# A change to a kernel

A Trainium2 kernel in raw Bass. Each change is traced through the code before it is run; then its result is given, and at the end why.

## The inputs

From the reference program:

~~~python
D_MODEL = 1024
BATCH = 1
SEQ = 256
DEPTH = 2
GRID_W = 64
CTX_LEN = 256
N_HEADS = 8
Q_LORA = 256
KV_LORA = 128
QK_NOPE = 64
QK_ROPE = 32
V_HEAD = 64
ATT_WIDTH = N_HEADS * V_HEAD
ATT_SCALE = (QK_NOPE + QK_ROPE) ** -0.5
ROPE_BASE = 10000.0
Q_BLOCK = 128
FOURIER_WIDTH = 256
POOL_WINDOWS = (2, 4, 8, 16)
POOL_GROUP = 64
POOL_WIDTH = POOL_GROUP * len(POOL_WINDOWS)
N_BRANCH = 3
IN_WIDTH = Q_LORA + KV_LORA + QK_ROPE + FOURIER_WIDTH + POOL_WIDTH + N_BRANCH * D_MODEL
SPLITS = (Q_LORA, Q_LORA + KV_LORA, Q_LORA + KV_LORA + QK_ROPE,
          Q_LORA + KV_LORA + QK_ROPE + FOURIER_WIDTH,
          Q_LORA + KV_LORA + QK_ROPE + FOURIER_WIDTH + POOL_WIDTH)
PEER_HEADS = 8
N_KEYS = 128
N_EXPERTS = N_KEYS * N_KEYS
PEER_QDIM = 256
PEER_TOPK = 16
TOKEN_BLOCK = 128
EPS = 1e-6
DEPTH_2 = 1
HEAD_DIM = 64
ATT_WIDTH_2 = D_MODEL // 2
RWKV_WIDTH = D_MODEL - ATT_WIDTH_2
ATT_HEADS = ATT_WIDTH_2 // HEAD_DIM
RWKV_HEADS = RWKV_WIDTH // HEAD_DIM
AAA_LORA = 64
def setup_inputs(seed=0):
    out = dict(first_inputs(seed))
    for name, value in second_inputs(seed + 1).items():
        if name != "x":
            out[name + "_2"] = value
    return out
def setup_inputs(seed=0):
    import zlib
    import numpy as np
    out = dict(_drawn_inputs(seed))
    spreads = {}
    factors = {'ctx': 3.729,
     'b_mod': 3.685,
     'norm1_g': 5.989,
     'norm2_g': 4.273,
     'b_gate': 8.0,
     'q_norm_g': 8.0,
     'kv_norm_g': 8.0,
     'pool_scale': 7.913,
     'final_g': 2.793,
     'norm1_g_2': 4.937,
     'q_norm_g_2': 8.0,
     'k_norm_g_2': 8.0,
     'w_decay_up_2': 7.856,
     'k_k_2': 5.664,
     'k_a_2': 4.375,
     'lnx_g_2': 8.0,
     'lnx_b_2': 33.274,
     'norm2_g_2': 8.0,
     'peer_w_query_2': 3.573,
     'peer_sub_keys1_2': 3.729,
     'peer_sub_keys2_2': 3.695,
     'peer_u_2': 4.027,
     'peer_v_2': 3.595}
    for name, (base, spread) in spreads.items():
        noise = np.random.default_rng([zlib.crc32(name.encode()), seed]).standard_normal(out[name].shape)
        drawn = base * np.exp(spread * noise) if base else spread * noise
        out[name] = __import__('jax').numpy.asarray(drawn.astype(out[name].dtype))
    for name, factor in factors.items():
        out[name] = (out[name] * factor).astype(out[name].dtype)
    return out
~~~

## The kernel

This version passes the check below. Parts that the changes do not touch are left out, as marked.

~~~python
import math
import numpy as np
import concourse.bass as bass
import concourse.mybir as mybir
from contextlib import ExitStack
F32 = mybir.dt.float32
U32 = mybir.dt.uint32
I32 = mybir.dt.int32
ALU = mybir.AluOpType
ACT = mybir.ActivationFunctionType
AX = mybir.AxisListType.X
M, AD, SU = ALU.mult, ALU.add, ALU.subtract
D = 1024
# ... lines 14 to 18 left out
def const_tables():
# ... lines 20 to 55 left out
    sel = np.zeros((4, 128, 128))
# ... lines 57 to 85 left out
class Mem:
    def __init__(self, arena, *ranges):
        self.arena, self.free = arena, [list(r) for r in ranges]
    def __call__(self, *shape, dt=F32):
        n = int(np.prod(shape))
        for r in self.free:
            if r[1] - r[0] >= n:
                a0 = r[0]
                r[0] += n
                break
        else:
            raise ValueError(f"no room for {shape}: {self.free}")
        a = self.arena[:, a0:a0 + n]
        if dt is not F32:
            a = a.bitcast(dt)
        names = "abcd"[:len(shape)]
        if len(shape) > 1:
            a = a.rearrange(f"p ({' '.join(names)}) -> p {' '.join(names)}", **{c: s for c, s in zip(names[1:], shape[1:])})
        return a
class Walk:
    def __init__(self, e, K):
        self.e, self.K, self.S = e, K, K.S
        self.got, self.put, self.known, self.latest, self.before = {}, {}, {}, None, None
        self.uses = [0] * 8
        self.rings = {k: Ring(v) for k, v in RINGS.items()}
# ... lines 111 to 114 left out
        self.rows, self.units = 0, 0
        self.base, self.shared = 0, 0
        self.halves_in = 0
    def wait_ge(self, sem, value):
        if value > self.known.get(sem.name, 0):
            self.e.wait_ge(sem, value)
            self.known[sem.name] = value
# ... lines 122 to 124 left out
    def inc(self, sem, n=1):
        self.put[sem.name] = self.put.get(sem.name, 0) + n
        self.before, self.latest = self.latest, (sem, self.put[sem.name])
        return sem, n
# ... lines 129 to 135 left out
        self.K.marks[name] = self.latest
    def bank(self, ring=None):
        ring = ring or self.ring
        i = ring.ids[ring.turn % len(ring.ids)]
        ring.turn += 1
        self.uses[i] += 1
        return Bank(i, self.uses[i], self.K.psum[:, 512 * i:512 * i + 512])
    def vacant(self, b):
        return self.S.free[b.i], b.n - 1
    def full(self, b):
        return self.S.full[b.i], b.n
    def drained(self, b):
        return self.S.free[b.i], b.n
    def fill(self, b):
        self.before, self.latest = self.latest, (self.S.full[b.i], b.n)
        return self.S.full[b.i], 1
    def drain(self, b):
        self.before, self.latest = self.latest, (self.S.free[b.i], b.n)
        return self.S.free[b.i], 1
# ... lines 155 to 164 left out
    def weave(self, front, back, rate, rings=("front", "back"), slots=(None, None), done=()):
        ring, slot = self.ring, self.slot
        done, owed, hold, steps, left = set(done), 0.0, 0, 0, True
        def unit():
            self.cost = 1.0
            self.ring = self.rings[rings[1]]
            self.slot = self.slots[slots[1]] if slots[1] else slot
            return next(back, "end")
        need = None
        while True:
            self.ring = self.rings[rings[0]]
            self.slot = self.slots[slots[0]] if slots[0] else slot
            need = next(front, "end")
            if need == "end":
                break
            steps += 1
            owed = min(owed + (rate(steps) if callable(rate) else rate), 8.0)
            while left and ((need and need not in done) or (owed >= 1.0 and steps >= hold)):
                said = unit()
                owed -= self.cost
                self.units += 1
                if said == "end":
                    left = False
                elif said:
                    if said[0] == "after":
                        hold = said[1]
                    else:
                        done.update(said[1:])
            assert not need or need in done or not left, need
        while left:
            left = unit() != "end"
            self.units += 1
        self.ring, self.slot = ring, slot
# ... lines 198 to 202 left out
        for _ in stage:
# ... lines 204 to 222 left out
    def units_of(self, n):
        for _ in range(n):
            yield
# ... lines 226 to 310 left out
    def second_norm(self, t):
        yield from self.units_of(4)
    def z_block(self, t, j):
        yield from self.units_of(2)
    def shift(self, j):
        yield
    def second_rows(self):
        pass
    def attend2(self):
# ... lines 320 to 331 stand in the diff
        pass
    def main(self):
        K, A, NB = self.K, self.K.A, self.K.NB
        GR, BG, BCR, GR2 = K.GR, K.BG, K.BCR, K.GR2
        area = lambda *ranges: Mem(K.arena, *ranges)
# ... lines 337 to 339 left out
        def temps(mem):
            return dict(qt=mem(768), kt=mem(768), kvt=mem(1024), junk=mem(256), rt=mem(3, 128), CQ=mem(2, 128), CK=mem(128))
        def peer_top(mem):
            m = dict(SV=mem(16, 16), SI=mem(16, 16, dt=U32), SF=mem(16, 16), tmp=mem(4, 128), CA=mem(8, 256),
# ... lines 344 to 469 left out
        self.weave(x_second(), self.modhalf(K.H2R, vectors), 0.65, rings=("five", "few"), slots=("two", "third"))
# ... lines 471 to 493 left out
        self.weave(self.gather([0, 1], tables, gelu, [(1, 0, 5), (1, 0, 5)]), queries_then_second(queries), RATE1, done=done)
        self.folded(6)
        self.fence()
        self.slot, self.ring = self.slots["three"], self.rings["wide"]
        self.run(self.second_norm(1))
        for n, j in enumerate(blocks):
# ... lines 500 to 505 left out
        self.second_there()
        def recur_and_first():
            yield from self.recur()
# ... lines 509 to 521 stand in the diff
        self.fence()
        self.ring = self.rings["wide"]
        self.run(self.project(2, 0, K.HT2, area((BG, NB))(512)))
# ... lines 525 to 529 left out
        self.slot, self.ring = self.slots["two"], self.rings["back"]
# ... lines 531 to 540 left out
def heads(a, n=64):
    return a.rearrange("p (h n) -> p h n", n=n)
def eight(a):
    return a.unsqueeze(2).to_broadcast([128, 8, 64])
# ... lines 545 to 548 left out
def groups(a):
    return a.rearrange("p (g h v) -> p g h v", g=2, h=4)
def pairs(a):
    return a.rearrange("p g h v -> p (g h v)")
def part(w, d, c, g):
    return w[64 * d:64 * d + 64, c, 4 * g:4 * g + 4, :].rearrange("p h s -> p (h s)")
def v4(a):
    return a.rearrange("p (h c s) -> p h c s", h=4, c=4)
def at4(w, t, hf):
    return w[:, 4 * t:4 * t + 4, 4 * hf:4 * hf + 4, :].rearrange("p c h s -> p h c s")
# ... lines 559 to 564 stand in the diff
        self.e.tensor_tensor(o, a, b, op).then_inc(*(inc or self.inc(self.S.vec)))
    def ts(self, o, a, s1, s2, op0, op1, inc=None, free=False):
        if not free:
            self.follow(inc)
        if s2 is None:
# ... lines 570 to 572 left out
    def stt(self, o, a, s, b, op0, op1, inc=None, free=False, accum=None):
# ... lines 574 to 576 left out
    def copy(self, o, a, inc=None):
        self.follow(inc)
        self.e.tensor_copy(o, a).then_inc(*(inc or self.inc(self.S.vec)))
    def red(self, o, a, op, inc=None):
        self.follow(inc)
        self.e.tensor_reduce(o, a, AX, op).then_inc(*(inc or self.inc(self.S.vec)))
    def recip(self, o, a, inc=None):
        self.follow(inc)
        self.e.reciprocal(o, a).then_inc(*(inc or self.inc(self.S.vec)))
    def memset(self, o, v, inc=None):
# ... lines 587 to 592 left out
        K, S = self.K, self.S
# ... lines 594 to 596 left out
        self.tt(K.svb, K.svb, K.cv, M, inc=self.inc(S.silu))
# ... lines 598 to 601 left out
        K, S = self.K, self.S
# ... lines 603 to 608 left out
    def modcols(self, at, cols, j):
        b = self.bank()
        self.wait_ge(*self.full(b))
        self.copy(cols[:, 8 * j:8 * j + 8], b.ap[:, 0:8], inc=self.drain(b))
        yield
    def affine(self, cols, who, HT):
        K = self.K
# ... lines 616 to 621 left out
    def modvec(self, l, at, js):
        K, S = self.K, self.S
        m = 2 if l < 2 else 1
        for j in js:
# ... lines 626 to 629 left out
            self.wait_ge(*self.full(b))
# ... lines 631 to 635 left out
            self.tt(md, b.ap[0:m, :], bias, AD, inc=self.drain(b))
            self.mark(("bias", l, j))
            yield
    def modhalf(self, at, vectors):
        K, S = self.K, self.S
        m = 2 if vectors[0][0] < 2 else 1
        md = K.arena[0:m, at + 1024:at + 1536]
        def finish(n, b):
            self.wait_ge(*self.full(b))
# ... lines 645 to 648 left out
            self.tt(md, b.ap[0:m, :], K.arena[0:m, at + 512 * (n % 2):at + 512 * (n % 2) + 512], AD, inc=self.drain(b))
# ... lines 650 to 665 left out
        S = self.S
# ... lines 667 to 671 left out
        K, S = self.K, self.S
# ... lines 673 to 688 left out
    def tok_major(self, l, c0, n, dst, HTs):
        self.load()
        for i in range(2 * len(HTs)):
            b = self.bank()
            if i % 2 == 0:
                self.wait_ge(*self.full(b))
                self.copy(dst(i), b.ap[:, 0:n], inc=self.drain(b))
# ... lines 696 to 699 left out
        K = self.K
# ... lines 701 to 709 left out
        self.tt(x2, r[2], r[0], AD, inc=turned and self.inc(turned))
    def latents(self, l, m, t, z, QT, KT, VV):
        K, S = self.K, self.S
# ... lines 713 to 727 left out
    def turns(self, l, m, t, z, QT, KT, VV):
        S, n = self.S, t % 2
# ... lines 730 to 736 left out
        if KT is not None:
            kr = z[:, 384:416]
# ... lines 739 to 748 left out
    def attend(self, nk, bufs, QT, kvs, AT):
        K, S = self.K, self.S
# ... lines 751 to 753 left out
        for s in range(19):
# ... lines 755 to 764 left out
            if 2 <= s < 18:
                bt = self.bank(second)
# ... lines 767 to 783 left out
        K = self.K
# ... lines 785 to 852 left out
        S = self.S
# ... lines 854 to 860 left out
    def top16(self, v, ix, src, tmp, b=None):
        e, S, n = self.e, self.S, len(v)
        self.wait_ge(*self.own())
        step = [None] * n
# ... lines 865 to 889 left out
        K, S = self.K, self.S
# ... lines 891 to 932 left out
        K, S = self.K, self.S
# ... lines 934 to 977 left out
        K, S = self.K, self.S
# ... lines 979 to 989 left out
        K, S = self.K, self.S
# ... lines 991 to 1004 left out
        K, S = self.K, self.S
        x, h, rs = K.XR[:, t, :], K.H2[:, t, :], K.small[:, t:t + 1]
        self.norm_scale(rs, D)
        self.stt(x, x, rs, K.final_g, M, M, inc=self.inc(S.final_x))
# ... lines 1009 to 1011 left out
        self.tt(h, h, self.sh, AD, inc=self.inc(S.modulated))
# ... lines 1013 to 1025 left out
    def shift(self, j):
        K = self.K
        n, o = (512, 512 * j) if j < 6 else (256, 3072)
        r = slice(o - 1536, o - 1536 + n)
        banks = [self.bank() for _ in range(4)]
        self.wait_ge(*self.full(banks[3]))
        for t in range(2):
            z, a, c = K.Z2[:, t, o:o + n], K.QN[:, 0:n], K.KN[:, 0:n]
            bp, bn = banks[2 * t], banks[2 * t + 1]
            self.tt(a, bp.ap[:, 0:n], K.MU[:, 0, r], M, inc=self.drain(bp))
            self.tt(c, bn.ap[:, 0:n], K.MU[:, 1, r], M, inc=self.drain(bn))
# ... lines 1037 to 1040 left out
    def attend2(self):
        K, S = self.K, self.S
        ss, mx, nm, rs = K.small[:, 0:8], K.small[:, 8:16], K.small[:, 16:24], K.small[:, 24:32]
        rows = K.rows2
        for t in range(2):
            for c0, dst, g in ((0, K.QN, "q_norm_g_2"), (512, K.KN, "k_norm_g_2")):
# ... lines 1047 to 1057 left out
                self.wait_ge(*self.full(b))
                yield
        inner, out = Ring(self.ring.ids[:-1]), Ring(self.ring.ids[-1:])
        def scores(t, h):
# ... lines 1062 to 1067 left out
            self.wait_ge(*self.full(b))
            self.stt(bi, b.ap[:, 0:256], 0.125, bi, M, AD, inc=self.drain(b))
# ... lines 1070 to 1078 left out
        for t in range(2):
# ... lines 1080 to 1085 left out
            self.wait_ge(*self.full(ab))
            self.wait_ge(S.prob2, 8 * t + 8)
            self.recip(rs, rs)
            self.tt(heads(K.MIX[:, t, 0:512]), heads(ab.ap), eight(rs), M, inc=self.drain(ab))
            yield
    def recur(self):
        K, S = self.K, self.S
        rows, s8, s8b = K.rows2, K.small[:, 40:48], K.small[:, 48:56]
        for t in range(2):
# ... lines 1095 to 1098 left out
            for d in range(2):
                yield
                b = self.bank()
                self.wait_ge(*self.full(b))
                self.tt(K.E_[d], b.ap, rows["w_decay0_2"][:, 512 * d:512 * d + 512], AD, inc=self.drain(b))
                b = self.bank()
                self.wait_ge(*self.full(b))
                self.tt(K.A_[d], b.ap, rows["a_gate0_2"][:, 512 * d:512 * d + 512], AD, inc=self.drain(b))
# ... lines 1107 to 1130 left out
            for hf in range(2):
# ... lines 1132 to 1136 left out
                for dst, f in ((K.AL, v4(K.T2)), (K.BE, v4(K.T1)), (K.KA, v4(K.T1)), (K.RO, at4(K.PI, t, hf))):
                    b = self.bank()
                    yield
                    self.wait_ge(*self.full(b))
                    self.tt(at4(dst, t, hf), f, v4(b.ap), M, inc=self.drain(b))
# ... lines 1142 to 1172 stand in the diff
            self.wait_ge(*self.full(b))
            self.tt(Q, Q, units4(b.ap), AD, inc=self.drain(b))
            self.bank()
            yield
        self.bank()
        self.bank()
        for ci in range(2):
            b = self.bank()
            self.wait_ge(*self.full(b))
            self.tt(q["ve"][:, 2 * ci:2 * ci + 2, :].rearrange("p g (h v) -> p g h v", h=4), groups(b.ap), K.hb4, M, inc=self.drain(b))
        yield
        b = self.bank()
# ... lines 1185 to 1191 stand in the diff
        yield
    def steps(self, bf, bt):
        K, S = self.K, self.S
        for ci in range(2):
            for d in range(2):
# ... lines 1197 to 1213 stand in the diff
        for t in range(2):
            self.wait_ge((S.summed0, S.summed1)[t], 1)
            y = K.psum[:, 512 * (6 + t):512 * (6 + t) + 512]
            self.red(s8, heads(y), AD)
            self.ts(s8, s8, 1.0 / 64, None, M, None)
            self.tt(heads(K.S2), heads(y), eight(s8), SU)
            self.tt(K.S1, K.S2, K.S2, M)
            self.red(s8, heads(K.S1), AD)
# ... lines 1222 to 1224 left out
            self.tt(heads(K.S2), heads(K.S2), eight(s8), M)
# ... lines 1226 to 1232 left out
class Tensor(Walk):
    zs, rows_of, latent_of = {}, {}, {}
    def mm(self, o, l, r, start, stop):
        return self.e.matmul(o, l, r, start=start, stop=stop)
    def turn4(self, b, src, fill=True):
        n = len(src)
        for i, (o, x) in enumerate(src):
            ins = self.e.transpose(o, x, self.K.ident)
            if i == n - 1 and fill:
                ins.then_inc(*self.fill(b))
# ... lines 1243 to 1253 left out
    def total(self, l, b, parts):
# ... lines 1255 to 1258 left out
        self.mm(c.ap[0:m, :], self.K.quad[:, c0:c0 + m], parts, True, True).then_inc(*self.fill(c))
        return c
    def modvec(self, l, at, js):
        K = self.K
        for j in js:
# ... lines 1264 to 1268 left out
            self.quarters(b, w, range(8), True).then_inc(*self.fill(b))
# ... lines 1270 to 1273 left out
    def modhalf(self, at, vectors):
        K, S = self.K, self.S
        parts = K.arena[:, at + 1536:at + 2048]
        last = None
        for l, j in vectors:
            b = self.bank()
            self.wait_ge(*self.vacant(b))
            for half in range(2):
# ... lines 1282 to 1285 left out
                i.then_inc(*(self.fill(b) if half else self.inc(S.half_read)))
# ... lines 1287 to 1297 left out
        K, S = self.K, self.S
# ... lines 1299 to 1304 left out
    def modcols(self, at, cols, j):
        K = self.K
# ... lines 1307 to 1312 left out
        ins.then_inc(*self.fill(b))
        yield
    def modulate(self, l, g, i0, who, HT):
        K, S = self.K, self.S
# ... lines 1317 to 1327 left out
    def tok_major(self, l, c0, n, dst, HTs):
# ... lines 1329 to 1331 left out
        for i in range(2 * len(HTs)):
# ... lines 1333 to 1337 left out
            ins.then_inc(*self.fill(b))
# ... lines 1339 to 1350 left out
        S = self.S
# ... lines 1352 to 1359 left out
    def products(self, l, m, t, z, QT, KT, VV):
        sq = self.sq
        if QT is not None:
            self.wait_ge(*self.drained(self.latent_of[0]))
            for j in range(2):
# ... lines 1365 to 1368 left out
                i.then_inc(*self.fill(bj))
# ... lines 1370 to 1379 left out
        S = self.S
# ... lines 1381 to 1399 left out
    def attend(self, nk, bufs, QT, kvs, AT):
        PT, PB = bufs
        first, second, out = self.attend_rings()
        made = {}
        for s in range(19):
# ... lines 1405 to 1427 left out
            if 2 <= s < 18:
                was = bt if s > 2 else None
                bt = self.bank(second)
# ... lines 1431 to 1441 left out
        K, sq = self.K, self.sq
# ... lines 1443 to 1535 left out
        S = self.S
# ... lines 1537 to 1553 left out
    def peer_first(self, l, t, QA, blk):
        K = self.K
# ... lines 1556 to 1562 left out
        ins.then_inc(*self.fill(b))
        yield
        for _ in range(5):
# ... lines 1566 to 1568 left out
        for _ in range(ha, hb, 4):
            for _ in range(5):
                yield
        for _ in range(6):
# ... lines 1573 to 1579 left out
        K, S = self.K, self.S
# ... lines 1581 to 1603 left out
        for _ in range(3):
            self.row()
    def second_norm(self, t):
        K, S = self.K, self.S
# ... lines 1608 to 1616 left out
    def z_block(self, t, j):
        K = self.K
# ... lines 1619 to 1629 left out
        ins.then_inc(*self.fill(b))
# ... lines 1631 to 1633 left out
    def shift(self, j):
        K = self.K
        n, o = (512, 512 * j) if j < 6 else (256, 3072)
        self.wait_ge(*self.drained(self.zs[1, j]))
        for t in range(2):
            z, other = K.Z2[:, t, o:o + n], K.Z2[:, 1 - t, o:o + n]
# ... lines 1640 to 1644 left out
            ins.then_inc(*self.fill(bp))
# ... lines 1646 to 1649 left out
            ins.then_inc(*self.fill(bn))
        yield
    def attend2(self):
        K, S = self.K, self.S
# ... lines 1654 to 1663 left out
        def scores(t, h):
            b = self.bank(inner)
            self.wait_ge(*self.vacant(b))
            self.mm(b.ap[:, 0:256], K.QT2[0:64, h, 128 * t:128 * t + 128], K.KT2[0:64, h, :], True, True).then_inc(*self.fill(b))
# ... lines 1668 to 1670 left out
        def values(t, h, ab):
# ... lines 1672 to 1680 left out
            if h == 7:
                ins.then_inc(*self.fill(ab))
# ... lines 1683 to 1692 left out
    def recur(self):
        K, S = self.K, self.S
        for t in range(2):
# ... lines 1696 to 1703 left out
            self.mm(b.ap, K.LTT[:, 2, :], K.LW[:, 4, :], True, True).then_inc(*self.fill(b))
            for d in range(2):
                yield
                for i in (0, 1):
                    b = self.bank()
                    self.wait_ge(*self.vacant(b))
                    self.mm(b.ap, K.LTT[0:64, i, :], K.LW[0:64, 2 * i + d, :], True, True).then_inc(*self.fill(b))
            yield
            yield
            self.wait_ge(*self.next(S.decayed, 2))
            for hf in range(2):
# ... lines 1715 to 1723 stand in the diff
                if hf == 0:
                    self.wait_ge(*self.next(S.keys_made))
                for n, src in enumerate((K.KK, K.KKA, K.KD, K.RR)):
                    b = self.bank()
                    self.wait_ge(*self.vacant(b))
                    if n == 3 and hf == 0:
# ... lines 1730 to 1748 stand in the diff
            for n in range(4):
                i = self.mm(b.ap[rows, 128 * n:128 * n + 128], l[:, n, :], r[:, n, :], True, True)
            i.then_inc(*self.fill(b))
            return b
        def turned(w):
            b = self.bank()
            self.wait_ge(*self.vacant(b))
# ... lines 1756 to 1777 stand in the diff
        for l, bl in ((L2, None), (L4, None), (L8, b7)):
            if bl:
                self.wait_ge(*self.drained(bl))
            bq = prod(l, Q)
            bt = turned(rows_.pop())
            yield
            self.wait_ge(*self.drained(bq))
        bx = prod(LO, Q)
        by = self.bank()
        self.wait_ge(*self.vacant(by))
        self.turn4(by, [(by.ap[:, 128 * n:128 * n + 128], Q[:, n, :]) for n in range(4)])
        for c in chunks:
            b = self.bank()
            self.wait_ge(*self.vacant(b))
            self.mm(b.ap, K.selT[:, c % 4, :], K.Z2[:, c // 4, 2560:3072], True, True).then_inc(*self.fill(b))
        yield
        self.wait_ge(*self.drained(bx))
        self.wait_ge(*self.drained(by))
        bq = prod(M2, L2)
# ... lines 1797 to 1863 stand in the diff
            self.wait_ge(*self.next(S.mixed))
            for j in range(2):
# ... lines 1866 to 1869 left out
class Scalar(Walk):
    def act(self, o, i, f, inc=None, scale=1.0, bias=0.0, accum=None, free=False):
# ... lines 1872 to 1874 left out
    def evict(self, b, o, i, scale=1.0):
        self.wait_ge(*self.full(b))
        self.act(o, i, ACT.Copy, scale=scale, inc=self.drain(b))
    def fence(self):
        K, S = self.K, self.S
        self.act(K.token_s, K.token_s2, ACT.Copy, inc=self.inc(S.fence_scalar))
# ... lines 1881 to 1895 left out
        K, S = self.K, self.S
# ... lines 1897 to 1903 left out
        self.act(K.svb, K.cv, ACT.Sigmoid, inc=self.inc(S.silu_sig))
        self.wait_ge(*self.next(S.x_in, 16 * 5))
    def tables(self):
        K, S = self.K, self.S
# ... lines 1908 to 1912 left out
        K, S = self.K, self.S
# ... lines 1914 to 1922 left out
        K, S = self.K, self.S
# ... lines 1924 to 1938 left out
    def modhalf(self, at, vectors):
        K, S = self.K, self.S
# ... lines 1941 to 1945 left out
        def store(n, b):
# ... lines 1947 to 1949 left out
            self.e.dma_start(K.modd[2 * l:2 * l + m, 512 * j:512 * j + 512], K.arena[0:m, at + 1024:at + 1536]).then_inc(*self.inc(S.mod_out[n % 2], 16))
# ... lines 1951 to 1970 left out
        S = self.S
        self.act(junk, x, ACT.Square, accum=o, inc=self.inc(S.norm_squares))
        self.wait_ge(*self.next(S.norm_mean))
        self.act(o, o, ACT.Sqrt, inc=self.inc(S.norm_root))
# ... lines 1975 to 1980 left out
        K, S = self.K, self.S
# ... lines 1982 to 1999 left out
    def latents(self, l, m, t, z, QT, KT, VV):
        K = self.K
        parts = ([(0, 256, 24, 2)] if QT is not None else []) + ([(256, 128, 26, 1)] if KT is not None else [])
        for c0, w, col, nk in parts:
            self.norm_scale(z[:, c0:c0 + w], K.small[:, 8 + c0 // 256:9 + c0 // 256], m["junk"][:, 0:w])
            b = self.bank()
            self.wait_ge(*self.full(b))
            for k in range(nk):
                o = m["CQ"][:, k, :] if nk == 2 else m["CK"]
                self.act(o, b.ap[:, 128 * k:128 * k + 128], ACT.Copy, scale=K.cols2[:, l, col + k:col + k + 1],
                         inc=self.drain(b) if k == nk - 1 else None)
# ... lines 2011 to 2025 left out
    def attend(self, nk, bufs, QT, kvs, AT):
        K, S = self.K, self.S
# ... lines 2028 to 2031 left out
        for s in range(19):
# ... lines 2033 to 2042 left out
            if 2 <= s < 18:
                bt = self.bank(second)
# ... lines 2045 to 2073 left out
        K = self.K
# ... lines 2075 to 2116 left out
        for _ in range(6):
            yield
    def peer_pick(self, t, ha, hb):
        K, S = self.K, self.S
        for _ in range(1 + 5 * len(range(ha, hb, 4)) + 6):
# ... lines 2122 to 2124 left out
        self.act(gt, gt, ACT.Exp, inc=self.inc(S.gate_exp))
# ... lines 2126 to 2131 left out
        K, S = self.K, self.S
# ... lines 2133 to 2162 left out
        K, S = self.K, self.S
# ... lines 2164 to 2170 left out
        K, S = self.K, self.S
# ... lines 2172 to 2189 left out
        for _ in range(4):
# ... lines 2191 to 2193 left out
        K, S = self.K, self.S
# ... lines 2195 to 2226 left out
    def recur(self):
        K, S = self.K, self.S
        s8 = K.small[:, 40:48]
        for t in range(2):
# ... lines 2231 to 2235 left out
            self.wait_ge(*self.full(b))
            self.act(K.LTT[0:64, 0:2, :], b.ap[0:64, 0:256].rearrange("p (a n) -> p a n", n=128), ACT.Copy)
            self.act(K.LTT[:, 2, :], b.ap[:, 256:384], ACT.Copy, inc=self.drain(b))
# ... lines 2239 to 2253 left out
            for hf in range(2):
                b = self.bank()
                self.wait_ge(*self.full(b))
                if hf:
                    self.wait_ge(*self.drained(used))
                self.act(at4(K.PI, t, hf), v4(b.ap), ACT.Exp, scale=-CE)
                self.act(K.T1, b.ap, ACT.Exp, scale=CE, inc=self.drain(b))
                yield
                b = self.bank()
                self.wait_ge(*self.full(b))
                self.act(K.T2, b.ap, ACT.Exp, scale=-CE, inc=self.drain(b))
                yield
# ... lines 2266 to 2271 stand in the diff
        q = K.PD[bf][d]
        pr = slice(64 * d, 64 * d + 64)
# ... lines 2274 to 2292 stand in the diff
            b = self.bank()
            self.evict(b, dst, b.ap.rearrange("p (n e i) -> p n e i", e=2, i=64)[:, :, d, :])
            yield
        power(L2)
        power(M2)
        self.bank()
        self.bank()
        yield
        self.bank()
        b = self.bank()
        self.evict(b, K.TA[bf][pr, :, :], units4(b.ap[pr, :]))
        power(q["tl"])
        yield
    def first_state(self):
# ... lines 2307 to 2318 stand in the diff
        s8 = K.small[:, 40:48]
        for t in range(2):
            self.wait_ge(*self.next(S.var_mean))
# ... lines 2322 to 2326 left out
class Pool(Walk):
    def modhalf(self, at, vectors):
        K, A, S = self.K, self.K.A, self.S
# ... lines 2330 to 2333 left out
        for n, (l, j) in enumerate(vectors):
            cs = slice(512 * j, 512 * j + 512)
# ... lines 2336 to 2345 left out
            self.e.dma_start(K.arena[0:m, at + 512 * (n % 2):at + 512 * (n % 2) + 512],
                             biases[0, cs].partition_broadcast(m)).then_inc(S.sum_bias[n % 2], 16)
# ... lines 2348 to 2350 left out
        K, S = self.K, self.S
# ... lines 2352 to 2377 left out
class Sync(Walk):
# ... lines 2379 to 2389 left out
        K, S = self.K, self.S
        self.e.dma_start(K.K0, K.A["k0"]).then_inc(S.const_in, 16)
        self.e.dma_start(K.cv, K.A["cvec"]).then_inc(S.const_in, 16)
    def modvec(self, l, at, js):
        K, A, S = self.K, self.K.A, self.S
# ... lines 2395 to 2399 left out
        for j in js:
            cs = slice(512 * j, 512 * j + 512)
            if j > 1:
                self.wait_ge(*K.marks["bias", l, j - 2])
            self.e.dma_start(K.arena[0:m, at + 512 * (j % 2):at + 512 * (j % 2) + 512],
                             biases[0, cs].partition_broadcast(m)).then_inc(S.bias_in[j % 2], 16)
# ... lines 2406 to 2440 left out
        K, A, S = self.K, self.K.A, self.S
# ... lines 2442 to 2447 left out
        K, A, S = self.K, self.K.A, self.S
# ... lines 2449 to 2463 left out
        K, A, S = self.K, self.K.A, self.S
# ... lines 2465 to 2470 left out
        K, S = self.K, self.S
# ... lines 2472 to 2482 left out
def memory(nc, ctx, K):
    K.NB = NB = 53200
    K.arena = arena = ctx.enter_context(nc.sbuf_tensor("arena", [128, NB], F32))
    K.psum = ctx.enter_context(nc.psum_tensor("ps", [128, 4096], F32))
    K.modd = nc.dram_tensor("mod_scratch", (5, 6144), F32, kind="Internal").ap()
    keep = Mem(arena, (0, NB))
    here = lambda: keep.free[0][0]
    K.XR, K.CR = keep(2, D), keep(2, D)
    K.K0 = keep(163)
    K.quad = K.K0[:, 160:163]
    K.ident, K.iota = K.K0[:, 16:144], K.K0[:, 144:160]
    K.before, K.after = K.K0[:, 15:143], K.K0[:, 17:145]
    K.small = keep(64)
    K.token_v, K.token_s, K.token_s2 = (K.small[0:1, 60 + i:61 + i] for i in range(3))
    K.token_s2 = K.small[:, 62:63]
    K.token_s = K.small[:, 61:62]
    K.cv, K.svb, K.cols2 = keep(53), keep(53), keep(2, 37)
    K.KE = keep(2048)
# ... lines 2501 to 2503 left out
    K.wbuf = [keep(4096) for _ in range(2)]
    K.BCR = BCR = here()
    K.rowbuf = [keep(D) for _ in range(4)]
    K.H2R = H2R = here()
    K.H2 = keep(4, D)
    K.EI, K.GT = keep(4, 128, dt=I32), keep(4, 128)
    K.GR = GR = here()
    K.BG, K.GR2 = GR + 9728, GR + 4096
    K.wbuf.append(arena[:, GR:GR + 4096])
    gm = Mem(arena, (GR, K.BG))
    K.ds, K.us = [gm(D) for _ in range(ND)], [gm(D) for _ in range(NU)]
    K.dg, K.AA, K.AW = [gm(128) for _ in range(4)], [gm(128) for _ in range(2)], [gm(128) for _ in range(2)]
    K.tpb = gm(512)
    K.HP, K.ap, K.av = K.psum[:, 0:1024], K.psum[:, 1024:1536], K.psum[:, 1536:2048]
    K.routed_at = [(0, 32, 64), (0,), (0, 32, 64), (0,)]
# ... lines 2519 to 2524 left out
    K.KC, c = consts(GROUP1)
    K.kcos, K.ksin = (c[k].rearrange("p (k n) -> p k n", n=256) for k in ("cos", "sin"))
    K.kpool = c["pool"].rearrange("p (g k n) -> p g k n", g=4, k=2)
    K.krc, K.krs = (c[k].rearrange("p (t a e) -> p t a e", t=2, a=2) for k in ("rcos", "rsin"))
    K.K2, c = consts(GROUP2)
# ... lines 2530 to 2533 left out
    zb, rb = K.BG, K.BG + 6656
# ... lines 2535 to 2555 left out
    rest = Mem(arena, (ab + 3072, K.BG), (mb, NB))
    K.E_ = [rest(512) for _ in range(2)]
# ... lines 2558 to 2560 left out
    K.KK, K.KKA, K.KD = (rest(8, 2, 64) for _ in range(3))
    lora = Mem(arena, (H2R, H2R + D))
    K.LT, K.LTT = lora(256), lora(3, 128)
    early = Mem(arena, (BCR, BCR + 2560), (rb + 1024, rb + 4608), (ab + 3072, K.BG), (mb, NB))
    late = Mem(arena, (2048, 4096), (BCR + 2560, H2R), (zb, zb + 2560), (zb + 3328, zb + 3328 + 2560), (ab, ab + 3072))
    def batch(mem):
# ... lines 2567 to 2572 stand in the diff
    K.UE, K.YE = [late(2, 4, 64) for _ in range(2)], [late(2, 4, 64) for _ in range(2)]
    K.S1, K.S2 = late(512), late(512)
def semaphores(nc, ctx):
# ... lines 2576 to 2600 left out
def program(nc, A, out, dbg):
    with ExitStack() as ctx:
# ... lines 2603 to 2608 left out
        def _(eng):
            Vector(eng, K).main()
        @block.tensor
        def _(eng):
            Tensor(eng, K).main()
        @block.scalar
        def _(eng):
            Scalar(eng, K).main()
        @block.gpsimd
        def _(eng):
            Pool(eng, K).main()
        @block.sync
        def _(eng):
# ... lines 2622 to 2667 left out
~~~

## The check

Each version is built for the chip and then run in the instruction-level simulator with its race detector on. The run must end, and the outputs must be finite and agree with the reference within bounds. A version can fail by a data race, a semaphore race, a deadlock, NaN or inf, wrong values, a read of memory that it has not written, or a refusal by the build. The simulator fills memory that was never written with NaN and refuses most reads of bytes that still belong to an earlier tile. The race detector takes semaphore waits and drains, with what follows from them, as order. Queue order serves between TensorE's matmuls and transposes, except in the row-tile case below; on another engine it does not order a compute instruction's write after an earlier compute instruction's read, whatever the distance. It also counts as data races, when nothing orders them, two engines on one PSUM bank and 32-partition quadrant, reads included; two matmuls from different row tiles of one tiling mode into one bank and quadrant; and two Pool instructions in which different Q7 cores both read or both write the same 16 partitions, the cores being counted from each operand's start partition. A wait on an engine's compute instruction covers its earlier compute instructions. Most reads of SBUF or PSUM bytes last written under another tensor's name are refused, padding included.

## Change 1, to the kernel above

~~~diff
--- before.py
+++ after.py
@@ -320,12 +320,14 @@
         yield from self.units_of(4 + 2 * (9 * 6 - 5))
     def recur(self):
         yield from self.units_of(34)
+    def grams(self, bf, bt):
+        yield from self.units_of(5)
     def prep(self, bf, d, chunks):
-        yield from self.units_of(9)
+        yield from self.units_of(8)
     def first_state(self):
         yield
     def steps(self, bf, bt):
-        yield from self.units_of(8)
+        yield from self.units_of(4)
     def close(self):
         yield from self.units_of(2)
     def store(self):
@@ -509,13 +511,14 @@
             self.fence()
             yield from preps(0)
         def preps(bt):
+            yield from self.grams(bt % 2, bt)
             for d in range(2):
                 yield from self.prep(bt % 2, d, chunks_of(bt, d))
         self.weave(recur_and_first(), self.attend2(), 2.0, rings=("step", "attend"))
         self.fence()
         self.run(self.first_state())
         for bt in range(4):
-            self.weave(self.steps(bt % 2, bt), preps(bt + 1) if bt < 3 else iter(()), 2.25, rings=("step", "prep"))
+            self.weave(self.steps(bt % 2, bt), preps(bt + 1) if bt < 3 else iter(()), 5.25, rings=("step", "prep"))
         self.fence()
         self.ring = self.rings["most"]
         self.run(self.close())
@@ -559,6 +562,7 @@
 def chunks_of(bt, d):
     return [2 * bt, 2 * bt + 1] if d == 0 else [7 - 2 * bt, 6 - 2 * bt]
 class Vector(Walk):
+    inverted = None
     def tt(self, o, a, b, op, inc=None, free=False):
         if not free:
             self.follow(inc)
@@ -1142,31 +1146,42 @@
                 self.mark("turned")
                 self.turned = self.own()
                 self.scaled_by = b
-    def prep(self, bf, d, chunks):
-        K, S = self.K, self.S
-        L, Mt, L2, M2, L4, M4, L8, Q, LO = K.TMP
-        q = K.PD[bf][d]
-        def masked(b, masks):
+    def grams(self, bf, bt):
+        K = self.K
+        def masked(masks):
+            b = self.bank()
             self.wait_ge(*self.full(b))
             for n, (mi, dst) in enumerate(masks):
                 last = n == len(masks) - 1
                 self.tt(dst, units4(b.ap), K.msk[:, mi, :].unsqueeze(1).to_broadcast([128, 4, 128]), M,
                         inc=self.drain(b) if last else None)
-        masked(self.bank(), ((d, L), (4 + d, LO)))
-        masked(self.bank(), ((1 - d, Mt),))
-        yield
-        self.tt(Q, K.ident.unsqueeze(1).to_broadcast([128, 4, 128]), Mt, SU, inc=self.inc(S.inverse0))
+        for d in range(2):
+            masked(((d, K.GRAM[d]["L"]), (4 + d, K.GRAM[d]["LO"])))
+        yield
+        for d in range(2):
+            masked(((1 - d, K.GRAM[d]["Mt"]),))
+        yield
+        for d in range(2):
+            masked(((6 + d, K.GRAM[d]["LK"]),))
+        yield
+        for name in ("rb", "rk"):
+            for d in range(2):
+                masked(((3 - d, K.PD[bf][d][name]),))
+            yield
+    def prep(self, bf, d, chunks):
+        K, S = self.K, self.S
+        L, Mt, L2, M2, L4, M4, L8, Q, LO = K.TMP
+        q = K.PD[bf][d]
+        if self.inverted:
+            self.wait_ge(*self.full(self.inverted))
+        self.tt(Q, K.ident.unsqueeze(1).to_broadcast([128, 4, 128]), K.GRAM[d]["Mt"], SU, inc=self.inc(S.inverse0))
         self.bank()
         self.bank()
         yield
-        b = self.bank()
-        masked(b, ((6 + d, K.LK),))
         self.bank()
         self.bank()
         yield
-        masked(self.bank(), ((3 - d, q["rb"]),))
         self.bank()
-        masked(self.bank(), ((3 - d, q["rk"]),))
         yield
         for i in range(3):
             b = self.bank()
@@ -1185,7 +1200,7 @@
         self.wait_ge(*self.full(b))
         self.tt(Q, Q, units4(b.ap), SU, inc=self.drain(b))
         self.bank()
-        self.bank()
+        self.inverted = self.bank()
         yield
     def first_state(self):
         self.memset(self.K.ST, 0.0, inc=self.inc(self.S.state))
@@ -1197,17 +1212,19 @@
                 b = self.bank()
                 self.wait_ge(*self.full(b))
                 self.tt(K.UE[d], groups(b.ap), K.hbn4, M, inc=self.drain(b))
-                yield
+            decay = K.small[:, 8 * ci:8 * ci + 8]
             for d in range(2):
                 pr, c = slice(64 * d, 64 * d + 64), chunks_of(bt, d)[ci]
-                b2, b3 = self.bank(), self.bank()
-                self.wait_ge(*self.full(b2))
-                self.tt(K.ST[pr, :], K.ST[pr, :], b2.ap[pr, :], AD, inc=self.drain(b2))
-                pc = K.PI[pr, c, :, 31 if d == 0 else 0]
-                self.tt(heads(K.ST[pr, :]), heads(K.ST[pr, :]), pc.unsqueeze(2).to_broadcast([64, 8, 64]), M, inc=self.inc(S.state))
-                self.wait_ge(*self.full(b3))
-                self.tt(K.YE[d], groups(b3.ap), K.hb4, M, inc=self.drain(b3))
-                yield
+                self.copy(decay[pr, :], K.PI[pr, c, :, 31 if d == 0 else 0])
+            yield
+            b2, b3 = self.bank(), [self.bank() for _ in range(2)]
+            for d in range(2):
+                self.wait_ge(*self.full(b3[d]))
+                self.tt(K.YE[d], groups(b3[d].ap), K.hb4, M, inc=self.drain(b3[d]))
+            self.wait_ge(*self.full(b2))
+            self.tt(K.ST, K.ST, b2.ap, AD, inc=self.drain(b2))
+            self.tt(heads(K.ST), heads(K.ST), eight(decay), M, inc=self.inc(S.state))
+            yield
     def close(self):
         K, S = self.K, self.S
         s8, rows = K.small[:, 40:48], K.rows2
@@ -1715,9 +1732,9 @@
                 for i0 in (0, 2):
                     b = self.bank()
                     self.wait_ge(*self.vacant(b))
-                    for d in range(2):
-                        for i in range(4):
-                            h = 4 * hf + i
+                    for i in range(4):
+                        h = 4 * hf + i
+                        for d in range(2):
                             ins = self.mm(b.ap[64 * d:64 * d + 64, 128 * i:128 * i + 128], K.E_[d][:, 64 * h:64 * h + 64], K.tri[:, i0 + d, :], True, True)
                     ins.then_inc(*self.fill(b))
                     yield
@@ -1730,19 +1747,29 @@
                         self.wait_ge(*self.next(S.bonus))
                     self.turn4(b, [(b.ap[:, 128 * i:128 * i + 128], src[:, 4 * hf + i, :, :].rearrange("p d c -> p (d c)")) for i in range(4)])
                     yield
+    def grams(self, bf, bt):
+        K = self.K
+        places = [(ci, g) for ci in range(2) for g in range(2)]
+        self.grammed = []
+        for l, r in ((K.AL, K.BE), (K.BE, K.AL), (K.AL, K.KA), (K.BE, K.RO), (K.KA, K.RO)):
+            banks = [self.bank() for _ in range(2)]
+            for b in banks:
+                self.wait_ge(*self.vacant(b))
+            for n, (ci, g) in enumerate(places):
+                for d in range(2):
+                    c = chunks_of(bt, d)[ci]
+                    i = self.mm(banks[d].ap[:, 128 * n:128 * n + 128], part(l, d, c, g), part(r, d, c, g), True, True)
+                    if n == 3:
+                        i.then_inc(*self.fill(banks[d]))
+            self.grammed.append(banks)
+            yield
     def prep(self, bf, d, chunks):
         K, S = self.K, self.S
         L, Mt, L2, M2, L4, M4, L8, Q, LO = K.TMP
+        L, Mt, LO, LK = (K.GRAM[d][k] for k in ("L", "Mt", "LO", "LK"))
         q = K.PD[bf][d]
         pr = slice(64 * d, 64 * d + 64)
         units = [(c, g) for c in chunks for g in range(2)]
-        def gram(l, r):
-            b = self.bank()
-            self.wait_ge(*self.vacant(b))
-            for n, (c, g) in enumerate(units):
-                i = self.mm(b.ap[:, 128 * n:128 * n + 128], part(l, d, c, g), part(r, d, c, g), True, True)
-            i.then_inc(*self.fill(b))
-            return b
         def prod(l, r, rows=slice(0, 128)):
             b = self.bank()
             self.wait_ge(*self.vacant(b))
@@ -1756,22 +1783,17 @@
             self.turn4(b, [(b.ap[:, 128 * n:128 * n + 128], w[:, c, 4 * g:4 * g + 4, :].rearrange("p h s -> p (h s)"))
                            for n, (c, g) in enumerate(units)])
             return b
-        b1, b2 = gram(K.AL, K.BE), gram(K.BE, K.AL)
-        yield
-        self.wait_ge(*self.drained(b1))
-        self.wait_ge(*self.drained(b2))
+        self.wait_ge(*self.drained(self.grammed[0][d]))
+        self.wait_ge(*self.drained(self.grammed[1][d]))
         b3, b4 = prod(Mt, L), prod(L, Mt)
         yield
-        gram(K.AL, K.KA)
         self.wait_ge(*self.drained(b3))
         self.wait_ge(*self.drained(b4))
         b5, b6 = prod(M2, L2), prod(L2, M2)
         yield
-        gram(K.BE, K.RO)
         self.wait_ge(*self.drained(b5))
         self.wait_ge(*self.drained(b6))
         b7 = prod(M4, L4)
-        bk = gram(K.KA, K.RO)
         yield
         self.wait_ge(*self.next(S.inverse0))
         rows_ = [K.AL, K.BE, K.KA]
@@ -1797,67 +1819,71 @@
         self.wait_ge(*self.drained(bq))
         self.wait_ge(*self.drained(bt))
         prod(K.AR, Q, rows=pr)
-        self.last_prep = prod(K.LK, Q)
+        self.last_prep = prod(LK, Q)
         yield
     def first_state(self):
         self.wait_ge(*self.next(self.S.state))
-        self.left, self.states, self.placing = {0: 8, 1: 8}, 0, None
+        self.left, self.states, self.placing = {0: 8, 1: 8}, 0, []
         yield
     def steps(self, bf, bt):
         K, S = self.K, self.S
+        q = K.PD[bf]
+        pr = [slice(64 * d, 64 * d + 64) for d in range(2)]
+        ug = [[K.UE[d][:, g, :, :].rearrange("p h v -> p (h v)") for g in range(2)] for d in range(2)]
         self.wait_ge(*self.drained(self.last_prep))
         for ci in range(2):
-            made = []
-            for d in range(2):
-                q, pr = K.PD[bf][d], slice(64 * d, 64 * d + 64)
-                b = self.bank()
+            made = [self.bank() for _ in range(2)]
+            for b in made:
                 self.wait_ge(*self.vacant(b))
-                self.wait_ge(S.state, max(1, self.states + d))
-                for g in range(2):
-                    n, cs = 2 * ci + g, slice(256 * g, 256 * g + 256)
-                    self.mm(b.ap[:, cs], K.TA[bf][pr, n, :], K.ST[pr, cs], True, False)
-                    i = self.mm(b.ap[:, cs], q["tl"][:, n, :], q["ve"][:, n, :], False, True)
-                i.then_inc(*self.fill(b))
-                made.append(b)
-                self.place()
-                yield
-            for d in range(2):
-                q, pr, c = K.PD[bf][d], slice(64 * d, 64 * d + 64), chunks_of(bt, d)[ci]
-                b2, b3 = self.bank(), self.bank()
-                ug = [K.UE[d][:, g, :, :].rearrange("p h v -> p (h v)") for g in range(2)]
-                self.wait_ge(*self.vacant(b3))
-                for g in range(2):
-                    n, cs = 2 * ci + g, slice(256 * g, 256 * g + 256)
-                    self.mm(b3.ap[:, cs], part(K.RO, d, c, g), K.ST[pr, cs], True, False)
-                    self.mm(b3.ap[:, cs], q["rk"][:, n, :], q["ve"][:, n, :], False, False)
+            self.states += 1
+            self.wait_ge(S.state, self.states)
+            for g in range(2):
+                n, cs = 2 * ci + g, slice(256 * g, 256 * g + 256)
+                for d in range(2):
+                    self.mm(made[d].ap[:, cs], K.TA[bf][pr[d], n, :], K.ST[pr[d], cs], True, False)
+                for d in range(2):
+                    i = self.mm(made[d].ap[:, cs], q[d]["tl"][:, n, :], q[d]["ve"][:, n, :], False, True)
+                    if g == 1:
+                        i.then_inc(*self.fill(made[d]))
+            self.place()
+            yield
+            b2, b3 = self.bank(), [self.bank() for _ in range(2)]
+            for b in b3:
+                self.wait_ge(*self.vacant(b))
+            for g in range(2):
+                n, cs = 2 * ci + g, slice(256 * g, 256 * g + 256)
+                for d in range(2):
+                    self.mm(b3[d].ap[:, cs], part(K.RO, d, chunks_of(bt, d)[ci], g), K.ST[pr[d], cs], True, False)
+                for d in range(2):
+                    self.mm(b3[d].ap[:, cs], q[d]["rk"][:, n, :], q[d]["ve"][:, n, :], False, False)
+                for d in range(2):
                     if g == 0:
                         self.wait_ge(*self.drained(made[d]))
-                    i = self.mm(b3.ap[:, cs], q["rb"][:, n, :], ug[g], False, True)
-                i.then_inc(*self.fill(b3))
-                self.wait_ge(*self.vacant(b2))
-                for g in range(2):
-                    n, cs = 2 * ci + g, slice(256 * g, 256 * g + 256)
-                    self.mm(b2.ap[pr, cs], q["kr"][:, n, :], q["ve"][:, n, :], True, False)
-                    i = self.mm(b2.ap[pr, cs], q["br"][:, n, :], ug[g], False, True)
-                i.then_inc(*self.fill(b2))
-                self.place()
-                self.placing = b3, c, d
-                yield
-            self.states += 2
+                    i = self.mm(b3[d].ap[:, cs], q[d]["rb"][:, n, :], ug[d][g], False, True)
+                    if g == 1:
+                        i.then_inc(*self.fill(b3[d]))
+            self.wait_ge(*self.vacant(b2))
+            for g in range(2):
+                n, cs = 2 * ci + g, slice(256 * g, 256 * g + 256)
+                for d in range(2):
+                    self.mm(b2.ap[pr[d], cs], q[d]["kr"][:, n, :], q[d]["ve"][:, n, :], True, False)
+                for d in range(2):
+                    i = self.mm(b2.ap[pr[d], cs], q[d]["br"][:, n, :], ug[d][g], False, True)
+            i.then_inc(*self.fill(b2))
+            self.placing = [(b3[d], chunks_of(bt, d)[ci], d) for d in range(2)]
+            yield
         if bt == 3:
             self.place()
     def place(self):
         K, S = self.K, self.S
-        if self.placing is None:
-            return
-        b3, c, d = self.placing
-        self.placing = None
-        self.wait_ge(*self.drained(b3))
-        ti = c // 4
-        self.left[ti] -= 1
-        i = self.mm(K.psum[:, 512 * (6 + ti):512 * (6 + ti) + 512], K.sel[:, c % 4, :], pairs(K.YE[d]), self.left[ti] == 7, self.left[ti] == 0)
-        if self.left[ti] == 0:
-            i.then_inc(*self.inc(S.summed0 if ti == 0 else S.summed1))
+        for b3, c, d in self.placing:
+            self.wait_ge(*self.drained(b3))
+            ti = c // 4
+            self.left[ti] -= 1
+            i = self.mm(K.psum[:, 512 * (6 + ti):512 * (6 + ti) + 512], K.sel[:, c % 4, :], pairs(K.YE[d]), self.left[ti] == 7, self.left[ti] == 0)
+            if self.left[ti] == 0:
+                i.then_inc(*self.inc(S.summed0 if ti == 0 else S.summed1))
+        self.placing = []
     def close(self):
         K, S = self.K, self.S
         for t in range(2):
@@ -2266,6 +2292,11 @@
                 for i in range(4):
                     used = self.bank()
                     yield
+    def grams(self, bf, bt):
+        for _ in range(5):
+            self.bank()
+            self.bank()
+            yield
     def prep(self, bf, d, chunks):
         K = self.K
         L, Mt, L2, M2, L4, M4, L8, Q, LO = K.TMP
@@ -2274,19 +2305,13 @@
         def power(dst):
             b = self.bank()
             self.evict(b, dst, units4(b.ap))
-        self.bank()
-        self.bank()
-        yield
         power(L2)
         power(M2)
         yield
-        self.bank()
         power(L4)
         power(M4)
         yield
-        self.bank()
         power(L8)
-        self.bank()
         yield
         for dst in (q["kr"], q["br"], K.AR):
             self.bank()
@@ -2307,12 +2332,9 @@
         yield
     def steps(self, bf, bt):
         for ci in range(2):
-            for d in range(2):
-                self.bank()
-                yield
-            for d in range(2):
-                self.bank()
-                self.bank()
+            for n in (2, 3):
+                for _ in range(n):
+                    self.bank()
                 yield
     def close(self):
         K, S = self.K, self.S
@@ -2567,6 +2589,9 @@
         return [dict(rb=mem(4, 128), rk=mem(4, 128), tl=mem(4, 128), br=mem(4, 64), kr=mem(4, 64), ve=mem(4, 256)) for _ in range(2)]
     K.TMP = [early(4, 128) for _ in range(9)]
     K.LK, K.AR = early(4, 128), early(4, 64)
+    L, Mt, L2, M2, L4, M4, L8, Q, LO = K.TMP
+    other = Mem(arena, (H2R, H2R + 2 * D))
+    K.GRAM = [dict(L=L, Mt=Mt, LO=LO, LK=K.LK), {k: other(4, 128) for k in ("L", "Mt", "LO", "LK")}]
     K.PD = [batch(early), batch(late)]
     K.TA = [early(4, 128), late(4, 128)]
     K.ST = late(512)
~~~

### Trace

1. The diff, hunk by hunk.
- Walk: `grams` added (5 units), `prep` 9→8, `steps` 8→4.
- main: `grams` runs before the two preps. Weave rate 2.25→5.25.
- Vector: class field `inverted`. `grams` masks ten banks, and `prep` starts with the Q write. `steps` copies decay into `small[:, 0:16]` and handles both directions with one b2 and two b3.
- Tensor recur: the i and d loops are swapped. `grams` is new, `prep` reads K.GRAM, and `steps`, `place` and `placing` are reshaped.
- Scalar: `grams`, `prep` and `steps` bank counts.
- memory: K.GRAM[1] is placed at H2R..H2R+2D.

2. Do unit counts agree? Vector `grams` yields after L/LO, after Mt, after LK, and for rb and rk: 5. Tensor yields once per pair of operands: 5. Scalar: 5. Vector `prep`: 3, then 3 in the loop, then 2, making 8. Tensor: b3/b4, b5/b6, b7, three loop trips, the select unit and the last, 8. Scalar: 8. `steps`: two per ci everywhere, 4. Back units are 5+8+8=21. At rate 5.25 the trips run 5, 5, 5 and 6, and the cap of 8 is never reached. All engines interleave alike.

3. Do bank turns agree? `grams`: 2 per unit on all three. `prep` in Tensor takes 2, 2, 1, then 2 three times, then 4 (bx, by, two selections), then 3 (bq, AR, last_prep). Vector takes 2, 2, 1, (b and one bank)×3, 4, 3. Scalar takes 2, 2, 1, 2×3, 4, 3. The evicting engine's position also matches: L8 is the single bank of unit 3, and TA is the second bank of the last unit. `steps` takes 2 and then 3, and Scalar's `for n in (2, 3)` matches.

4. Can the three simultaneous banks in `steps` deadlock? Tensor waits `vacant` on both b3 before filling b2. With a step ring of three ids, made=0,1, b2=2, b3=0,1, so b3 needs only the made drains, which Vector issues in its first unit. The next ci has made=2,0, which needs b2 and b3[0] drained, and both come in Vector's second unit. A ring of two ids would give b3[1] the bank of b2 and hang. RINGS is in the left-out lines. Banks 6 and 7 hold the sums, leaving six for "step" and "prep". The printed lines show no failure here, but the point stays open.

5. Gram matmuls: row tiles at partitions 0 and 64 now alternate. d=0 writes `banks[0]` and d=1 writes `banks[1]`, never one bank together. A bank that later changes direction passes through `vacant`, meaning Vector has read it. No conflict of row tiles.

6. Gram contents. `places` walks (ci,g) with `chunks_of(bt, d)[ci]`, the same order as the old `units`. For bt=0, d=1 the chunks are 7,7,6,6. Masks: AL·BE gives d and 4+d, BE·AL gives 1-d, AL·KA gives 6+d, BE·RO and KA·RO give 3-d. These are the removed assignments.

7. Who orders the reads of the masked results? L and LO have `drained(self.grammed[0][d])`, because the drain rides on the last mask, LO. Mt has `grammed[1][d]`. LK, rb and rk are written by Vector before `inc=self.inc(S.inverse0)` of the first prep, and Tensor waits `next(S.inverse0)`, which covers Vector's earlier instructions. The removed waits leave no gap.

8. Does the moved Q write overtake an earlier reader? At prep d=1 Tensor may still run AR·Q and LK·Q of prep d=0. Vector first waits `full(self.inverted)`, and `inverted` is the third bank of the last unit, that of `prod(LK, Q)`. Full increments come only from Tensor in use order. For the next bt's d=0, the same wait or an already known later one holds. The first prep has None, but the fence and ten gram waits precede it.

9. Are GRAM[0] values alive until used? Prep d=0 consumes L, Mt, LO and LK. The powers overwrite only L2, M2, L4, M4 and L8. Prep d=1 reads GRAM[1], untouched between. The next `grams` overwrites them after waiting on banks filled behind the previous prep in Tensor's queue. Scalar rewrites L2 for d=1 only after `full(b3)`, which lies behind the old prod(M2, L2).

10. GRAM[1] space: 4×512=2048 floats, exactly 2D. Its first 1024 overlap LT and LTT (640 floats). Their last readers are recur matmuls; the fence and the gram `full` waits stand between. H2R+1024..2048 was earlier the modhalf scratch and an H2 row. Whether attend2, woven with the first `grams`, keeps anything there is decided in lines 2535 to 2560, left out. No printed line puts anything of attend2 there.

11. Old rb/rk readers: `grams` for bt+1 writes PD[(bt+1)%2], last read in steps(bt-1), and the mask waits on a later Tensor fill. TA and tl are covered by `drained(self.last_prep)`, Scalar's last eviction. ve precedes the Q subtraction that Tensor waits on.

12. State semaphore. The memset gives 1. The first ci has states=1 and waits 1; Vector increments once per ci, so the second waits 2 and the last (eighth) waits 8. Vector updates ST after `full(b2)`, which lies behind both ST readers (TA and RO matmuls), so the write is ordered.

13. Accumulation flags. made[d]: start on g=0, accumulate, then start on g=1 once g=0 is complete. b3[d]: start, middle, stop within each g. b2: the d=0 and d=1 starts hit quadrants 0-1 and 2-3; the Trainium skill's PSUM page says a first matmul clears bits only in the quadrants written, so neither clears the other's open group. g=1 starts after g=0 has stopped. All 128 partitions × 512 columns of b2 are written before Vector reads them.

14. UE and YE. Next UE[d] is written after the next made fill, behind all ug readers. `place()` reads YE[0] and YE[1] before the next b3 fills, and Vector rewrites YE only after those. It waits `drained(b3)`. Each ti gets 8 placements; `left` goes to 7 first (start) and 0 last (increment), and the bt==3 tail issues the last pair.

15. Decay. `copy(decay[pr, :], K.PI[pr, c, :, 31 if d == 0 else 0])` fills both halves, so `eight(decay)` reads eight written columns on 128 partitions. attend2 also uses small 0:16, but it ended before the fence. Input and output partitions match. Add then multiply keeps the old arithmetic. The body of `follow` is left out; the ST add and multiply were adjacent before too, and the decay copies call `follow` like them.

16. Recur swap: each output is a closed single matmul in its own columns and half; only the order changed, and the last one still carries the fill.

17. Weighing: counts, orders, flags and values close in the printed lines. The riskiest new access is Vector's early Q write, closed by `self.wait_ge(*self.full(self.inverted))`. What remains open is the step ring's size (deadlock if two) and any hidden tenant of H2R+1024 (race). The forecast is a pass.

Verdict before the run: it passes the check (chance of passing: 82 in 100).

### Result

The version passed the check. It also gave the right result on a Trainium2 chip.

## Why change 1 passed

A near version failed with a data race:

~~~text
RaceCondition: Single-core race (core 0)
READ(arena) without proper synchronization with prior op WRITE(arena) which is DVE instruction #3026, but this READ is only synchronized with DVE instructions through #3025.
Prior Instruction I-7018 : DVE TensorTensor wait:S[free4]>=130 out=[dt.float32@arena_set+46495:[[53200, 128], [1, 512]]] in=[dt.float32@arena_set+4112:[[53200, 128], [0, 4], [1, 128]], dt.float32@arena_set+23455:[[53200, 128], [1, 512]]] op=AluOpType.subtract  update:S[inverse0]++1
[cut]
~~~

From that version to this one:

~~~diff
--- before.py
+++ after.py
@@ -563,4 +563,5 @@
     return [2 * bt, 2 * bt + 1] if d == 0 else [7 - 2 * bt, 6 - 2 * bt]
 class Vector(Walk):
+    inverted = None
     def tt(self, o, a, b, op, inc=None, free=False):
         if not free:
@@ -1172,4 +1173,6 @@
         L, Mt, L2, M2, L4, M4, L8, Q, LO = K.TMP
         q = K.PD[bf][d]
+        if self.inverted:
+            self.wait_ge(*self.full(self.inverted))
         self.tt(Q, K.ident.unsqueeze(1).to_broadcast([128, 4, 128]), K.GRAM[d]["Mt"], SU, inc=self.inc(S.inverse0))
         self.bank()
@@ -1198,5 +1201,5 @@
         self.tt(Q, Q, units4(b.ap), SU, inc=self.drain(b))
         self.bank()
-        self.bank()
+        self.inverted = self.bank()
         yield
     def first_state(self):
~~~

The easiest break is the moved write of Q. `prep` now opens on Vector with `self.tt(Q, ..., K.GRAM[d]["Mt"], SU, inc=self.inc(S.inverse0))`. Q is one buffer for both directions, and the previous `prep` ends with Tensor reading it in `prod(K.AR, Q, rows=pr)` and `prod(LK, Q)`.

In the old kernel, masks such as `masked(self.bank(), ((d, L), (4 + d, LO)))` came first. Their `full` waits were met by gram matmuls queued on Tensor behind those reads. Moving the masks into `grams` removes that protection between d=0 and d=1.

The new version stores the bank of the last product in `self.inverted` and waits for its `full` first. By the check's stated rule, that wait also covers Tensor's earlier instructions.

The near version lacks exactly this wait. Its message names the subtraction with `update:S[inverse0]++1` as DVE #3026, and an unnamed read synchronized only through #3025. Number 3025 is likely the preceding `self.tt(Q, Q, units4(b.ap), SU, inc=self.drain(b))`, and the read likely one of the two final products. The printed wait, `S[free4]>=130`, orders nothing against those products. Write and read are then unordered.

The trace in hindsight. The forecast was right. Step 8 decided it: it asked whether the moved Q write overtakes AR·Q and LK·Q, and closed this with `full(self.inverted)`, the third bank of the last unit. The counts recompute: 21 back units taken as 5, 5, 5 and 6; a state wait of 8 on the last trip; 8 placements per sum; 2048 floats for the second GRAM set.

Step 4 left the size of the step ring open and step 10 left possible tenants past H2R+1024 open; both rested on left-out lines. The pass settles both for the check: no hang and no race occurred. Step 15 noted that the body of `follow` is left out.

To carry over. When work is moved out of a routine that reuses a scratch buffer, find which removed wait was also holding the first write back behind the previous call's readers, and check that a wait on the last reader's completion replaces it.
